# A change to a kernel

A Trainium2 kernel in Tile for eight cores. Each change is traced through the code before it is run; then its result is given, and at the end why.

## The inputs

From the reference program:

~~~python
D_MODEL = 1024
BATCH = 1
SEQ = 1024
DEPTH = 1
HEAD_DIM = 64
MIX_WIDTH = D_MODEL
A_HEADS = (MIX_WIDTH // 2) // HEAD_DIM
A_KV_HEADS = 2
A_GROUP = A_HEADS // A_KV_HEADS
B_HEADS = (MIX_WIDTH // 2) // HEAD_DIM
WINDOW = 128
BLOCK = 128
D_FF = 4 * D_MODEL
EPS = 1e-6
A_Q_W = A_HEADS * HEAD_DIM
A_KV_W = A_KV_HEADS * HEAD_DIM
B_W = B_HEADS * HEAD_DIM
IN_SPLITS = tuple(np.cumsum([A_Q_W, A_KV_W, A_KV_W, B_W, B_W, B_W]).tolist())
IN_WIDTH = A_Q_W + 2 * A_KV_W + 3 * B_W + B_HEADS
kernel_name = "hybrid_swa_sinks_fox_sqrelu"
_drawn_inputs = setup_float32
def setup_float32(seed: int = 0) -> dict:
    key = jax.random.key(0)
    ks = jax.random.split(key, 14)
    f32 = jnp.float32
    x = jax.random.normal(ks[0], (BATCH, SEQ, D_MODEL), f32)
    attn_norm_g = 1.0 + 0.02 * jax.random.normal(ks[1], (D_MODEL,), f32)
    w_in = jax.random.normal(ks[2], (D_MODEL, IN_WIDTH), f32) * D_MODEL ** -0.5
    b_forget = 2.0 + 0.5 * jax.random.normal(ks[3], (B_HEADS,), f32)
    q_norm_a = 1.0 + 0.02 * jax.random.normal(ks[4], (HEAD_DIM,), f32)
    k_norm_a = 1.0 + 0.02 * jax.random.normal(ks[5], (HEAD_DIM,), f32)
    sink_logits = 0.5 * jax.random.normal(ks[6], (A_HEADS,), f32)
    q_norm_b = 1.0 + 0.02 * jax.random.normal(ks[7], (HEAD_DIM,), f32)
    k_norm_b = 1.0 + 0.02 * jax.random.normal(ks[8], (HEAD_DIM,), f32)
    w_out = jax.random.normal(ks[9], (MIX_WIDTH, D_MODEL), f32) * MIX_WIDTH ** -0.5
    mlp_norm_g = 1.0 + 0.02 * jax.random.normal(ks[10], (D_MODEL,), f32)
    w_up = jax.random.normal(ks[11], (D_MODEL, D_FF), f32) * D_MODEL ** -0.5
    w_down = jax.random.normal(ks[12], (D_FF, D_MODEL), f32) * D_FF ** -0.5
    return {"x": x, "attn_norm_g": attn_norm_g, "w_in": w_in, "b_forget": b_forget,
            "q_norm_a": q_norm_a, "k_norm_a": k_norm_a, "sink_logits": sink_logits,
            "q_norm_b": q_norm_b, "k_norm_b": k_norm_b, "w_out": w_out,
            "mlp_norm_g": mlp_norm_g, "w_up": w_up, "w_down": w_down}
def setup_float32(seed=0):
    import zlib
    import numpy as np
    out = dict(_drawn_inputs(seed))
    spreads = {}
    factors = {'attn_norm_g': 4.898,
     'q_norm_a': 8.0,
     'k_norm_a': 8.0,
     'q_norm_b': 8.0,
     'k_norm_b': 8.0,
     'mlp_norm_g': 8.97,
     'sink_logits': 8.0}
    for name, (base, spread) in spreads.items():
        noise = np.random.default_rng([zlib.crc32(name.encode()), seed]).standard_normal(out[name].shape)
        drawn = base * np.exp(spread * noise) if base else spread * noise
        out[name] = __import__('jax').numpy.asarray(drawn.astype(out[name].dtype))
    for name, factor in factors.items():
        out[name] = (out[name] * factor).astype(out[name].dtype)
    return out
def setup_inputs():
    return {k: jnp.asarray(v).astype(jnp.bfloat16) for k, v in setup_float32(0).items()}
~~~

## The kernel

This version passes the check below.

~~~python
import ml_dtypes
import numpy as np
import concourse.bass as bass
import concourse.tile as tile
from concourse import mybir
from concourse.kernels.custom_comms.operand import DstId, get_peer_info, remote_transfer
from concourse.libnrt import PhysicalAddress, logical_to_physical_core_id
F32 = mybir.dt.float32
BF = mybir.dt.bfloat16
FP = mybir.dt.float16
ALU = mybir.AluOpType
ACT = mybir.ActivationFunctionType
AX = mybir.AxisListType
P = 128
NB = 8
GROUPS = [list(range(8))]
TG = [(0, 3), (3, 8)]
NEG = -1.0e30
EPS = 1e-6
MANUAL = {mybir.EngineType.PE, mybir.EngineType.Activation, mybir.EngineType.DVE, mybir.EngineType.Pool}
def input_shard_spec():
    return {}
def core_on_chip(arm, r):
    lg = arm.logical - arm.logical % 8 + r
    return PhysicalAddress.from_phys(logical_to_physical_core_id(lg, arm.node_id_4), node_id=arm.node_id_4)
def split_mask(mask):
    bits = [1 << b for b in range(16) if mask >> b & 1]
    n = len(bits) // 8
    return [sum(bits[g * n : (g + 1) * n]) for g in range(8)]
def tables():
    q = np.arange(P)[:, None]
    k = np.arange(P)[None, :]
    ident = np.eye(P, dtype=np.float32)
    causal = np.where(k <= q, 0.0, NEG).astype(np.float32)
    tri = (q <= k).astype(np.float32)
    ones = np.ones((P, P), np.float32)
    cst = np.concatenate([ident, causal, causal.T, tri, ones], 1)
    ab = np.zeros((8, P, 4 * P), np.float32)
    for h in range(8):
        s = 2.0 ** -(h + 1)
        diag = np.where(k <= q, -s * (q - k), NEG)
        prev = np.where(k > q, -s * (q + P - k), NEG)
        ab[h] = np.concatenate([prev, diag, prev.T, diag.T], 1)
    return cst.astype(ml_dtypes.bfloat16), ab.astype(ml_dtypes.bfloat16)
def kernel(tc, ins, outs):
    nc = tc.nc
    pid_s = nc.sync.partition_id()
    pid_g = nc.gpsimd.partition_id()
    pid_a = nc.scalar.partition_id()
    cst_np, ab_np = tables()
    cst_d = nc.inline_tensor(cst_np, name="cst_tab")
    ab_d = nc.inline_tensor(ab_np, name="ab_tab")
    x = ins["x"][0]
    w_in = ins["w_in"].rearrange("(c p) e -> p c e", p=P)
    w_out = ins["w_out"]
    w_up = ins["w_up"].rearrange("(c p) e -> p c e", p=P)
    w_down = ins["w_down"].rearrange("(c p) e -> p c e", p=P)
    out = outs[0][0]
    nc.scalar.preload_act_table_set("natural_log_exp_and_others")
    from contextlib import ExitStack
    with ExitStack() as st:
        cp = st.enter_context(tc.sbuf_pool(name="const", bufs=1))
        wp = st.enter_context(tc.sbuf_pool(name="wts", bufs=1))
        sp = st.enter_context(tc.sbuf_pool(name="work", bufs=2))
        ps = st.enter_context(tc.psum_pool(name="ps", bufs=1))
        xlo = wp.tile([P, 4, 1024], BF, name="xlo", tag="xlo")
        xhi = wp.tile([P, 4, 1024], BF, name="xhi", tag="wd1_2")
        xT = [(xlo if i < 4 else xhi)[:, i % 4, :].rearrange("p (c t) -> p c t", c=8) for i in range(NB)]
        x0 = cp.tile([P, 1024], BF, name="x0")
        cst = cp.tile([P, 5 * P], BF, name="cst")
        wraw = wp.tile([P, 8, 512], BF, name="wraw", tag="wd1_3")
        g1r = cp.tile([8, P], BF, name="g1r")
        nc.sync.dma_start(out=x0[:], in_=x[0:P, :])
        nc.scalar.dma_start(out=cst[:, 0:P], in_=cst_d[:, 0:P])
        nc.scalar.dma_start(out=g1r[:], in_=ins["attn_norm_g"].rearrange("(c p) -> c p", p=P))
        wslot = wraw[:, :, 0:384].rearrange("p c (g u e) -> p c g u e", g=3, u=2)
        def wload(eng, pid, c0, g, u):
            col = (768 + 512 * g + pid * 64) if u == 0 else (pid * 64 if g == 0 else 384 + 128 * g + (pid // 4) * 64)
            cs = slice(c0, c0 + 4)
            eng.dma_start(out=wslot[:, cs, g, u, :], in_=w_in[:, cs, bass.ds(col, 64)])
        for c0, g in ((0, 0), (0, 1), (4, 0), (4, 1), (4, 2)):
            wload(nc.sync, pid_s, c0, g, 0)
        for c0, g in ((0, 0), (0, 1), (4, 0), (4, 1)):
            wload(nc.scalar, pid_a, c0, g, 1)
        wload(nc.gpsimd, pid_g, 0, 2, 0)
        wload(nc.gpsimd, pid_g, 0, 2, 1)
        nc.gpsimd.dma_start(out=wraw[:, :, 384:385], in_=w_in[:, :, bass.ds(2304 + pid_g, 1)])
        wload(nc.gpsimd, pid_g, 4, 2, 1)
        nc.sync.dma_start_transpose(out=xT[1], in_=x[P : 2 * P, :])
        sb = cp.tile([P, 2], BF, name="sb")
        for o, n in enumerate(("sink_logits", "b_forget")):
            nc.sync.dma_start(
                out=sb[:, o : o + 1],
                in_=ins[n][bass.ds(pid_s, 1)].rearrange("(o f) -> o f", o=1).broadcast_to([P, 1]),
            )
        gq = cp.tile([P, 4, 64], BF, name="gq")
        for o, n in enumerate(("q_norm_b", "q_norm_a", "k_norm_b", "k_norm_a")):
            nc.gpsimd.dma_start(
                out=gq[:, o, :], in_=ins[n].rearrange("(o f) -> o f", o=1).broadcast_to([P, 64])
            )
        nc.sync.dma_start_transpose(out=xT[2], in_=x[2 * P : 3 * P, :])
        nc.sync.dma_start(out=cst[:, P:], in_=cst_d[:, P:])
        abm = cp.tile([P, 4 * P], BF, name="abm")
        nc.sync.dma_start(out=abm[:], in_=ab_d[bass.ds(pid_s, 1), :, :].rearrange("o p f -> (o p) f"))
        for i in range(3, NB):
            nc.sync.dma_start_transpose(out=xT[i], in_=x[i * P : (i + 1) * P, :])
        g2 = cp.tile([P, 8], BF, name="g2")
        nc.sync.dma_start(out=g2[:], in_=ins["mlp_norm_g"].rearrange("(c p) -> p c", p=P))
        xown = cp.tile([P, 1024], BF, name="xown")
        nc.sync.dma_start(
            out=xown[:],
            in_=x.rearrange("(i r a) d -> r i a d", i=8, r=8)[bass.ds(pid_s, 1)].rearrange("o i a d -> (o i) a d"),
        )
        wo = wp.tile([P, 8, 1024], BF, name="wo")
        for j in range(4):
            for z in range(2):
                nc.sync.dma_start(
                    out=wo[64 * z : 64 * z + 64, 2 * j : 2 * j + 2, :],
                    in_=w_out[z * 512 + j * 128 : z * 512 + (j + 1) * 128, :].rearrange("(r p) e -> p r e", p=64),
                )
        wu = [wp.tile([P, 8, 512], BF, name=f"wu{j}", tag=f"wu{j}") for j in range(8)]
        for j in range(8):
            n = 2 if j < 3 else 1
            for c in range(0, 8, n):
                nc.sync.dma_start(
                    out=wu[j][:, c : c + n, :], in_=w_up[:, c : c + n, j * 512 : (j + 1) * 512]
                )
        wd = [[wp.tile([P, 8, 512], BF, name=f"wd{h}_{j}", tag=f"wd{h}_{j}") for j in range(4)] for h in range(2)]
        for h in range(2):
            for j in range(4):
                for c in range(8):
                    nc.sync.dma_start(
                        out=wd[h][j][:, c : c + 1, :],
                        in_=w_down[:, j * 8 + c : j * 8 + c + 1, h * 512 : (h + 1) * 512],
                    )
        man = tc.manual_schedule(engines=MANUAL)
        st.enter_context(man)
        epsb = cp.tile([P, 1], F32, name="epsb")
        nc.vector.memset(epsb[:], EPS)
        onesb = cp.tile([P, 1], BF, name="onesb")
        nc.vector.memset(onesb[:], 1.0)
        qkT = cp.tile([P, 4, 1024], FP, name="qkT")
        vab = cp.tile([P, NB, 2, 65], BF, name="vab")
        nc.vector.memset(vab[:, :, :, 64:65], 1.0)
        tsrc = [cp.tile([P, 4, P], FP, name=f"tsrc{i}") for i in range(3)]
        maug = [cp.tile([P, 2, P], FP, name=f"maug{i}") for i in range(2)]
        es = [cp.tile([P, 2], F32, name=f"es{i}") for i in range(2)]
        for i in range(3):
            nc.vector.memset(tsrc[i][:], 0.0)
            nc.vector.memset(tsrc[i][:, 2:4, 64:65], 64.0)
            nc.vector.memset(tsrc[i][:, 0:1, 65:67], 64.0)
        for i in range(2):
            nc.vector.memset(maug[i][:], 0.0)
            nc.vector.memset(es[i][:], 0.0)
        spsum = cp.tile([P, 1], F32, name="spsum")
        nc.vector.memset(spsum[:], 0.0)
        idb = cst[:, 0:P]
        idf = cp.tile([P, P], FP, name="idf")
        nc.vector.tensor_copy(idf[:], idb)
        g1f = cp.tile([P, 8], F32, name="g1f")
        g1p = ps.tile([P, 8], BF, name="g1p", tag="tq")
        nc.tensor.transpose(g1p[:], g1r[:], idb[0:8, 0:8])
        nc.vector.tensor_copy(g1f[:], g1p[:])
        win = cp.tile([P, 8, 385], FP, name="win", tag="win")
        def scale_win(cs):
            for c in cs:
                if c % 4 < 3:
                    nc.vector.tensor_scalar(
                        out=win[:, c, :], in0=wraw[:, c, 0:385], scalar1=g1f[:, c : c + 1], scalar2=None, op0=ALU.mult
                    )
                else:
                    nc.scalar.activation(
                        out=win[:, c, :], in_=wraw[:, c, 0:385], func=ACT.Copy, scale=g1f[:, c : c + 1]
                    )
        recv = [cp.tile([16 * (b - a), 8, P], BF, name=f"recv{g}") for g, (a, b) in enumerate(TG)]
        S = {}
        R = {}
        def T0():
            tp = ps.tile([P, 8, P], BF, name="tp", tag="tp")
            for c in range(8):
                nc.tensor.transpose(tp[:, c, :], x0[:, c * P : (c + 1) * P], idb)
            warm = ps.tile([P, 4, P], BF, name="warm", tag="tq")
            for k in range(40):
                nc.tensor.transpose(warm[:, k % 4, :], idb, idb)
            nc.vector.tensor_copy(xT[0], tp[:])
        def Tsq(i):
            R["sqx", i] = sqx = sp.tile([P, 8, P], BF, name="sqx", bufs=3)
            (nc.vector if i < 4 else nc.gpsimd).tensor_tensor(out=sqx[:], in0=xT[i], in1=xT[i], op=ALU.mult)
        def J1(i):
            S[i] = {}
            pj = ps.tile([P, 512], F32, name="pj", tag="tp" if i % 2 else "pj")
            S[i]["pj"] = pj
            for c in range(6):
                nc.tensor.matmul(pj[:, 0:385], xT[i][:, c, :], win[:, c, :], start=(c == 0), stop=False)
        def J2(i):
            sqx, pj = R["sqx", i], S[i]["pj"]
            for c in range(6, 8):
                nc.tensor.matmul(pj[:, 0:385], xT[i][:, c, :], win[:, c, :], start=False, stop=(c == 7))
            for c in range(8):
                nc.tensor.matmul(pj[:, 385:386], sqx[:, c, :], onesb[:], start=(c == 0), stop=(c == 7))
        def N1(i):
            b = S[i]
            b["pjs"] = pj = sp.tile([P, 386], F32, name="pjs")
            nc.scalar.copy(pj[:], b["pj"][:, 0:386])
        def N1b(i):
            b = S[i]
            pj = b["pjs"]
            b["r"] = r = sp.tile([P, 1], F32, name="r")
            nc.scalar.activation(out=r[:], in_=pj[:, 385:386], func=ACT.Ln, scale=1.0 / 1024, bias=epsb[:])
            b["sq"] = sq = sp.tile([P, 256], F32, name="sq", bufs=1)
            nc.scalar.activation(out=sq[:], in_=pj[:, 0:256], func=ACT.Square)
            nc.scalar.activation(out=r[:], in_=r[:], func=ACT.Exp, scale=-0.5)
            b["pg"] = pg = sp.tile([P, 256], F32, name="pg", bufs=1)
            nc.gpsimd.tensor_tensor(out=pg[:], in0=pj[:, 0:256], in1=gain[:], op=ALU.mult)
            if i < 4 or i == 7:
                VB(i)
        def VB(i):
            nc.gpsimd.tensor_scalar(
                out=vab[:, i, :, 0:64], in0=S[i]["pjs"][:, 256:384].rearrange("p (g d) -> p g d", g=2),
                scalar1=S[i]["r"][:], scalar2=None, op0=ALU.mult,
            )
        def A1(i):
            b = S[i]
            b["z"] = z = sp.tile([P, 1], F32, name="z")
            nc.scalar.activation(
                out=z[:], in_=b["pjs"][:, 384:385], func=ACT.Identity, scale=b["r"][:], bias=R["sbf"][:, 1:2]
            )
            yield
            b["a"] = a = sp.tile([P, 1], F32, name="a")
            nc.scalar.activation(out=a[:], in_=z[:], func=ACT.Abs)
            yield
            nc.scalar.activation(out=a[:], in_=a[:], func=ACT.Exp, scale=-1.0)
            yield
            nc.scalar.activation(out=a[:], in_=a[:], func=ACT.Ln, bias=1.0)
        def N2(i):
            b = S[i]
            pj = b["pjs"]
            b["v"] = v = sp.tile([P, 1], F32, name="v")
            nc.vector.tensor_scalar(
                out=v[:], in0=pj[:, 385:386], scalar1=64 * EPS / 1024, scalar2=64 * EPS * EPS,
                op0=ALU.mult, op1=ALU.add,
            )
            yield
            b["rs"] = rs = sp.tile([P, 4], F32, name="rs")
            nc.vector.tensor_reduce(
                out=rs[:], in_=b["sq"][:].rearrange("p (g d) -> p g d", g=4), axis=AX.X, op=ALU.add
            )
        def N3(i):
            b = S[i]
            rs = b["rs"]
            nc.scalar.activation(out=rs[:], in_=rs[:], func=ACT.Ln, bias=b["v"][:])
            nc.scalar.activation(out=rs[:], in_=rs[:], func=ACT.Exp, scale=-0.5)
        def TS(i):
            b = S[i]
            rs = b["rs"]
            nc.vector.tensor_tensor(
                out=tsrc[i % 3][:, :, 0:64],
                in0=b["pg"][:].rearrange("p (g d) -> p g d", g=4),
                in1=rs[:].unsqueeze(2).broadcast_to([P, 4, 64]),
                op=ALU.mult,
            )
        def N5(i):
            b = S[i]
            spl = sp.tile([P, 1], F32, name="spl")
            nc.vector.scalar_tensor_tensor(
                out=spl[:], in0=b["z"][:], scalar=0.0, in1=b["a"][:], op0=ALU.min, op1=ALU.subtract
            )
            yield
            hl = R["hl", i]
            nc.vector.tensor_copy(hl[:, 0:1], spl[:])
            yield
            nc.vector.tensor_tensor(out=hl[:, 1:2], in0=spl[:], in1=hl[:, 0:1], op=ALU.subtract)
            R["spl"] = spl
        def H(i):
            if i < NB - 1:
                spl = R["spl"]
                nc.gpsimd.tensor_tensor(out=spsum[:], in0=spsum[:], in1=spl[:], op=ALU.add)
                R["hl", i + 1] = h2 = sp.tile([P, 4], FP, name="hl", bufs=3)
                nc.gpsimd.tensor_copy(h2[:, 2:3], spsum[:])
                nc.gpsimd.tensor_tensor(out=h2[:, 3:4], in0=spsum[:], in1=h2[:, 2:3], op=ALU.subtract)
        def C(i, own=True):
            hl = R["hl", i]
            R["c1"] = c1 = S[i]["pj"][:, 400:401] if own else R["acc"][:, 130:131]
            nc.tensor.matmul(c1, tri, hl[:, 0:1], start=True, stop=False)
            nc.tensor.matmul(c1, tri, hl[:, 1:2], start=False, stop=(i == 0))
            if i > 0:
                nc.tensor.matmul(c1, ones, hl[:, 2:3], start=False, stop=False)
                nc.tensor.matmul(c1, ones, hl[:, 3:4], start=False, stop=True)
        def CE(i):
            c1 = R["c1"]
            ts = tsrc[i % 3]
            nc.vector.tensor_scalar(
                out=ts[:, 2, 65:66], in0=c1, scalar1=-1.0 / 64, scalar2=None, op0=ALU.mult
            )
            yield
            nc.vector.scalar_tensor_tensor(
                out=ts[:, 2, 66:67], in0=c1, scalar=-1.0 / 64, in1=ts[:, 2, 65:66], op0=ALU.mult, op1=ALU.subtract
            )
        def Q(i):
            ts = tsrc[i % 3]
            S[i]["tq"] = tq = ps.tile([P, 4, P], FP, name="tq", tag="tq")
            for s in range(4):
                nc.tensor.transpose(tq[:, s, :], ts[:, s, :], idf[:])
        def QE(i):
            nc.vector.tensor_copy(qkT[0:67, :, i * P : (i + 1) * P], S[i]["tq"][0:67, :, :])
        def chunks(i):
            lo = 0 if i > 0 else 1
            blks = [("A", s) for s in range(lo, 2)] + [("B", j) for j in range(i + 1)]
            return [blks[a : a + 4] for a in range(0, len(blks), 4)], lo
        def S1(i):
            t0 = slice(i * P, (i + 1) * P)
            chs, lo = chunks(i)
            S[i]["s1"] = []
            for ci, ch in enumerate(chs):
                s = ps.tile([P, 512], F32, name="s", tag="s", bufs=4)
                nA = sum(1 for t, _ in ch if t == "A")
                bl = [j for t, j in ch if t == "B"]
                if nA:
                    a0 = (i - 1 + lo) * P
                    nc.tensor.matmul(s[:, 0 : nA * P], idb, abm[:, lo * P : 2 * P], start=True, stop=False)
                    nc.tensor.matmul(
                        s[:, 0 : nA * P], qkT[0:67, 1, t0], qkT[0:67, 3, a0 : (i + 1) * P], start=False, stop=True
                    )
                if bl:
                    b0, b1 = bl[0], bl[-1]
                    has_d = b1 == i
                    nc.tensor.matmul(
                        s[:, nA * P : (nA + len(bl)) * P], qkT[0:67, 0, t0], qkT[0:67, 2, b0 * P : (b1 + 1) * P],
                        start=True, stop=not has_d,
                    )
                    if has_d:
                        e = nA + len(bl)
                        nc.tensor.matmul(
                            s[:, (e - 1) * P : e * P], idb, cmask[:, 0:P], start=False, stop=True
                        )
                S[i]["s1"].append((s, nA, len(bl)))
        def MAX(i):
            S[i]["mx"] = mx = sp.tile([P, 4], F32, name="mx")
            nb = 0
            for s, nA, nB in S[i]["s1"]:
                if nA == nB:
                    nc.vector.reduce_max(
                        mx[:, 0:2], s[:, 0 : (nA + nB) * P].rearrange("p (g f) -> p g f", g=2), axis=AX.X
                    )
                    nb += 1
                else:
                    if nA:
                        nc.vector.reduce_max(mx[:, 0:1], s[:, 0 : nA * P], axis=AX.X)
                    if nB:
                        nb += 1
                        nc.vector.reduce_max(mx[:, nb : nb + 1], s[:, nA * P : (nA + nB) * P], axis=AX.X)
                S[i]["nb"] = nb
                yield
        def MX(i):
            mx, nb = S[i]["mx"], S[i]["nb"]
            mg = maug[i % 2]
            if nb > 1:
                nc.vector.reduce_max(mx[:, 1:2], mx[:, 1 : nb + 1], axis=AX.X)
            yield
            nc.vector.tensor_scalar(
                out=mg[:, 1, 64:65], in0=mx[:, 0:1], scalar1=R["sbf"][:, 0:1], scalar2=-1.0 / 64, op0=ALU.max, op1=ALU.mult
            )
            yield
            nc.vector.tensor_scalar(
                out=mg[:, 0, 64:65], in0=mx[:, 1:2], scalar1=-1.0 / 64, scalar2=None, op0=ALU.mult
            )
        def ES(i):
            nc.scalar.activation(
                out=es[i % 2][:, 0:1], in_=maug[i % 2][:, 1, 64:65], func=ACT.Exp, scale=64.0, bias=R["sbf"][:, 0:1]
            )
        def M(i, tag="s", bufs=4):
            tm = ps.tile([P, 2, P], FP, name="tm", tag=tag, bufs=bufs)
            for s in range(2):
                nc.tensor.transpose(tm[:, s, :], maug[i % 2][:, s, :], idf[:])
            nc.scalar.copy(qkT[64:65, 0:2, i * P : (i + 1) * P], tm[64:65, :, :])
        def S2(i):
            t0 = slice(i * P, (i + 1) * P)
            chs, lo = chunks(i)
            S[i]["p"] = {}
            S[i]["s2"] = []
            for ci, ch in enumerate(chs):
                if i == 5 and ci == 1:
                    s = ps.tile([P, 4, P], F32, name="s2", tag="acc")
                else:
                    s = ps.tile([P, 4, P], F32, name="s2", tag="s", bufs=4)
                for b, (t, j) in enumerate(ch):
                    if t == "A":
                        kb = i - 1 + j
                        nc.tensor.matmul(
                            s[:, b, :], idb, abm[:, (2 + j) * P : (3 + j) * P], start=True, stop=False
                        )
                        nc.tensor.matmul(
                            s[:, b, :], qkT[0:67, 3, kb * P : (kb + 1) * P], qkT[0:67, 1, t0], start=False, stop=True
                        )
                    else:
                        nc.tensor.matmul(
                            s[:, b, :], qkT[0:67, 2, j * P : (j + 1) * P], qkT[0:67, 0, t0], start=True, stop=(j < i)
                        )
                        if j == i:
                            nc.tensor.matmul(s[:, b, :], idb, cmask[:, P : 2 * P], start=False, stop=True)
                S[i]["s2"].append((s, ch))
        def EXs(i):
            for ci in range(len(S[i]["s2"])):
                EX(i, ci)
                yield
        def EX(i, ci):
            s, ch = S[i]["s2"][ci]
            p = sp.tile([P, 4, P], BF, name="p", bufs=5)
            nc.scalar.activation(out=p[:, 0 : len(ch), :], in_=s[:, 0 : len(ch), :], func=ACT.Exp)
            for b, tj in enumerate(ch):
                S[i]["p"][tj] = p[:, b, :]
        def PV(i):
            lo = 0 if i > 0 else 1
            pt = S[i]["p"]
            S[i]["acc"] = acc = R["acc"][:, 0:130].rearrange("p (g d) -> p g d", g=2)
            for s in range(lo, 2):
                nc.tensor.matmul(acc[:, 0, :], pt["A", s], vab[:, i - 1 + s, 1, :], start=(s == lo), stop=(s == 1))
            for j in range(i + 1):
                nc.tensor.matmul(acc[:, 1, :], pt["B", j], vab[:, j, 0, :], start=(j == 0), stop=(j == i))
        def PN(i):
            acc = S[i]["acc"]
            den = sp.tile([P, 2], F32, name="den")
            nc.vector.tensor_tensor(out=den[:], in0=acc[:, :, 64], in1=es[i % 2][:], op=ALU.add)
            yield
            nc.vector.reciprocal(den[:], den[:])
            yield
            mix = sp.tile([P, 2, 64], BF, name="mix")
            nc.vector.tensor_tensor(
                out=mix[:], in0=acc[:, :, 0:64], in1=den[:].unsqueeze(2).broadcast_to([P, 2, 64]), op=ALU.mult
            )
            S[i] = dict(mix=mix)
        def OPT(g):
            n = 16 * (TG[g][1] - TG[g][0])
            rT = ps.tile([P, 8, n], BF, name="rT", tag="tq")
            for r in range(8):
                nc.tensor.transpose(rT[:, r, :], recv[g][:, r, :], idb[0:n, 0:n])
            mT = sp.tile([P, 8, n], BF, name=f"mT{g}", tag="mT")
            yield
            if g == 0:
                nc.scalar.copy(mT[:], rT[:])
            else:
                nc.vector.tensor_copy(mT[:], rT[:])
            R["mT", g] = mT
            yield
        def OP(g, z, parts, tag, bufs=1, evac=True, mid=False):
            mT = R["mT", g]
            hs = slice(TG[g][0] * 16, TG[g][1] * 16)
            nt = hs.stop - hs.start
            n = 8 // parts
            po = ps.tile([P, n, nt], F32, name="po", tag=tag, bufs=bufs)
            cs = slice(z * n, z * n + n)
            for c in range(n):
                w = slice((z * n + c) * P, (z * n + c + 1) * P)
                nc.tensor.matmul(po[:, c, :], xown[:, w], idb[:, hs], start=True, stop=False)
                for r in range(8):
                    nc.tensor.matmul(po[:, c, :], wo[:, r, w], mT[:, r, :], start=False, stop=(r == 7))
                if mid and 2 * c + 2 == n:
                    yield
            if not evac:
                yield
            nc.vector.tensor_tensor(
                out=R["hT"][:, cs, hs], in0=po[:], in1=R["g2f"][:, cs].unsqueeze(2).broadcast_to([P, n, nt]),
                op=ALU.mult,
            )
            yield
            nc.scalar.copy(R["x1T"][:, cs, hs], po[:])
            nc.scalar.activation(out=R["sqT"][:, cs, hs], in_=po[:], func=ACT.Square)
        def U(g, j, tag, pool=False, bufs=1):
            hs = slice(TG[g][0] * 16, TG[g][1] * 16)
            nt = hs.stop - hs.start
            pu = ps.tile([P, 4, nt], F32, name="pu", tag=tag, bufs=bufs)
            for f in range(4):
                for c in range(8):
                    nc.tensor.matmul(
                        pu[:, f, :], wu[j][:, c, f * P : (f + 1) * P], R["hT"][:, c, hs],
                        start=(c == 0), stop=(c == 7),
                    )
                if f < 3:
                    yield
            rl = sp.tile([P, 4, nt], F32, name="rl", tag="rl", bufs=2)
            nc.scalar.activation(out=rl[:], in_=pu[:], func=ACT.Relu)
            hd = R["hid"][:, j, :, hs]
            if pool:
                nc.gpsimd.tensor_tensor(out=hd, in0=rl[:], in1=rl[:], op=ALU.mult)
            else:
                nc.vector.scalar_tensor_tensor(
                    out=hd, in0=pu[:], scalar=0.0, in1=rl[:], op0=ALU.max, op1=ALU.mult
                )
            yield
        def X1a(h):
            if h == 0:
                R["xt"] = ps.tile([P, 8, P], BF, name="xt", tag="tq")
                R["ssp"] = ps.tile([P, 512], F32, name="ssp", tag="acc")
            for c in range(4 * h, 4 * h + 4):
                nc.tensor.transpose(R["xt"][:, c, :], R["x1T"][:, c, :], idb)
            for c in range(4 * h, 4 * h + 4):
                nc.tensor.matmul(R["ssp"][:, 0:1], R["sqT"][:, c, :], onesb[:], start=(c == 0), stop=(c == 7))
        def X1():
            R["tail"] = tail = wp.tile([P, 8, 1024], BF, name="tail", tag="wo")
            nc.vector.tensor_copy(tail[:, 0, :], R["xt"][:].rearrange("p c d -> p (c d)"))
            r2 = sp.tile([P, 1], F32, name="r2")
            nc.vector.tensor_scalar(
                out=r2[:], in0=R["ssp"][:, 0:1], scalar1=1.0 / 1024, scalar2=EPS, op0=ALU.mult, op1=ALU.add
            )
            nc.vector.reciprocal(r2[:], r2[:])
            R["r2"] = r2
        def send(i):
            mix = S[i]["mix"]
            g = next(k for k, (a, b) in enumerate(TG) if a <= i < b)
            a, b = TG[g]
            cc = R["cc"]
            incs[g] += cc.remote_dma_broadcast_einops(
                recv[g][16 * (i - a) : 16 * (i - a) + 16, :, :],
                mix[:].rearrange("p g d -> p (g d)"),
                remote_sem=cc.sems[g],
                rearrange="R (S a) f -> S a R f",
            )
        def arrive(g):
            cc = R["cc"]
            cc.wait_inc(cc.sems[g], incs[g], acquire=[recv[g][:]])
        def weave(*gens):
            gens = [g for g in gens if g is not None]
            while gens:
                gens = [g for g in gens if next(g, gens) is None]
        utags = ["tp", "pj", "tp", "tq", "pj", "s", "tp", "pj"]
        def U0(j):
            tag = utags[j] if j < 8 else utags[j % 2]
            return U(j // 8, j % 8, tag, pool=j < 3, bufs=4 if tag == "s" else 1)
        if True:
            with ExitStack() as est:
                incs = [0, 0]
                T0()
                Tsq(0)
                scale_win(range(8))
                cmask = cst[:, P : 3 * P]
                tro = cp.tile([P, 2 * P], FP, name="tro")
                tri = tro[:, 0:P]
                ones = tro[:, P : 2 * P]
                R["sbf"] = sbf = cp.tile([P, 2], F32, name="sbf")
                g2f = cp.tile([P, 8], F32, name="g2f")
                gain = cp.tile([P, 256], F32, name="gain")
                nc.gpsimd.memset(gain[:, 128:256], 1.0)
                nc.gpsimd.tensor_tensor(
                    out=gain[:, 0:128].rearrange("p (g d) -> p g d", g=2),
                    in0=gq[:, 0:2, :], in1=gq[:, 2:4, :], op=ALU.mult,
                )
                nc.gpsimd.tensor_scalar(
                    out=gain[:, 0:128], in0=gain[:, 0:128], scalar1=8.0, scalar2=None, op0=ALU.mult
                )
                def banks(tag="acc"):
                    R["acc"] = ps.tile([P, 512], F32, name="acc", tag=tag)
                def quarters():
                    for j in range(16):
                        yield from U0(j)
                fq = quarters()
                def fill(n):
                    for _ in range(n):
                        next(fq)
                R["hl", 0] = sp.tile([P, 4], FP, name="hl", bufs=3)
                ok = lambda i: 0 <= i < NB
                for s in range(NB):
                    if s == 4:
                        cc = R["cc"] = est.enter_context(
                            tc.collective(replica_groups=GROUPS, shared_outs=[r[:] for r in recv], sems=2)
                        )
                    if s == 2:
                        banks()
                        J1(s)
                        J2(s)
                        N3(1)
                        weave(N5(1))
                        H(1)
                    if ok(s - 2):
                        Q(s - 2)
                        QE(s - 2)
                    if s == 3:
                        Tsq(4)
                    if ok(s - 1) and s != 2:
                        N3(s - 1)
                    pn = 4 < s < 8
                    weave(N5(s - 1) if ok(s - 1) and s != 2 else None, PN(s - 5) if pn else None)
                    if pn:
                        send(s - 5)
                    if ok(s - 1) and s != 2:
                        H(s - 1)
                    if s > 4:
                        VB(s - 1)
                    if ok(s - 3):
                        ES(s - 3)
                    if ok(s - 1):
                        TS(s - 1)
                    if s != 2:
                        banks()
                        J1(s)
                        if s == 0:
                            Tsq(1)
                            nc.vector.tensor_copy(sbf[:], sb[:])
                            nc.vector.tensor_copy(tro[:], cst[:, 3 * P : 5 * P])
                        J2(s)
                    if 3 < s < NB - 1:
                        Tsq(s + 1)
                    if ok(s - 3):
                        M(s - 3)
                    if ok(s - 1):
                        C(s - 1, s > 3)
                        weave(CE(s - 1))
                    if 0 < s < 3:
                        Tsq(s + 1)
                    N1(s)
                    N1b(s)
                    if ok(s - 2):
                        S1(s - 2)
                        mx = MAX(s - 2)
                        if s == 7:
                            Q(6)
                            next(mx)
                            QE(6)
                        weave(mx)
                    if ok(s - 3):
                        S2(s - 3)
                    weave(EXs(s - 3) if ok(s - 3) else None, A1(s))
                    weave(MX(s - 2) if ok(s - 2) else None, N2(s))
                    if s == 4:
                        nc.vector.tensor_copy(g2f[:], g2[:])
                    if ok(s - 4):
                        PV(s - 4)
                mid = cp.tile([P, 3, 1024], BF, name="mid", tag="win")
                R["hT"] = mid[:, 0, :].rearrange("p (c t) -> p c t", c=8)
                R["x1T"] = mid[:, 1, :].rearrange("p (c t) -> p c t", c=8)
                R["sqT"] = mid[:, 2, :].rearrange("p (c t) -> p c t", c=8)
                R["hid"] = wp.tile([P, 8, 4, P], BF, name="hid", tag="xlo")
                R["g2f"] = g2f
                S1(6)
                arrive(0)
                op0 = OPT(0)
                next(op0)
                banks("pj")
                PV(4)
                N3(7)
                weave(N5(7), PN(3))
                send(3)
                M(5, "tp", 1)
                ES(5)
                next(op0)
                TS(7)
                C(7, False)
                weave(CE(7))
                m6 = MAX(6)
                next(m6)
                S2(5)
                weave(EXs(5))
                Q(7)
                QE(7)
                next(m6)
                oa = OP(0, 0, 2, "tp", evac=False)
                next(oa)
                weave(m6)
                S1(7)
                weave(MX(6))
                next(oa)
                ob = OP(0, 1, 2, "s", 4, evac=False, mid=True)
                next(ob)
                M(6, "tq", 1)
                next(ob)
                m7 = MAX(7)
                next(m7)
                banks("acc")
                PV(5)
                next(m7)
                S2(6)
                next(m7)
                weave(PN(4))
                send(4)
                weave(oa, EXs(6))
                ES(6)
                next(ob)
                weave(MX(7))
                fill(4)
                weave(PN(5))
                send(5)
                M(7, "tq", 1)
                ES(7)
                banks("acc")
                PV(6)
                fill(2)
                S2(7)
                weave(EXs(7), ob)
                weave(PN(6))
                send(6)
                fill(6)
                banks("acc")
                PV(7)
                weave(PN(7))
                send(7)
                arrive(1)
                fill(14)
                weave(OPT(1))
                fill(4)
                weave(OP(1, 0, 2, "s", 4))
                weave(OP(1, 1, 2, "s", 4))
                fill(2)
                X1a(0)
                for j in range(8):
                    fill(4)
                    if j == 1:
                        X1a(1)
                        X1()
            tail = R["tail"]
            every = [wp.tile([P, 2, 8, 256], BF, name=f"every{h}", tag=f"wu{h}") for h in range(2)]
            for e in every:
                nc.gpsimd.memset(e[:], 0.0)
            with tc.collective(replica_groups=GROUPS, shared_outs=[e[:] for e in every], sems=4) as c2:
                for q in range(4):
                    yq = tail[:, 1, q * 256 : (q + 1) * 256]
                    parts = [(0, 256)] if q < 3 else [(0, 128), (128, 256)]
                    for a, b in parts:
                        pd = ps.tile([P, 512], F32, name="pd", tag="s", bufs=4)
                        for fb in range(32):
                            nc.tensor.matmul(
                                pd[:, a:b],
                                R["hid"][:, fb // 4, fb % 4, :],
                                wd[q // 2][fb // 8][:, fb % 8, (q % 2) * 256 + a : (q % 2) * 256 + b],
                                start=(fb == 0), stop=(fb == 31),
                            )
                        nc.vector.scalar_tensor_tensor(
                            out=yq[:, a:b], in0=pd[:, a:b], scalar=R["r2"][:],
                            in1=tail[:, 0, q * 256 + a : q * 256 + b], op0=ALU.mult, op1=ALU.add,
                        )
                    ev = every[q // 2][:, q % 2]
                    for arm in tc.SwitchCoreId([mybir.EngineType.Pool]):
                        rank = arm.logical % 8
                        base = core_on_chip(arm, 0)
                        peer = get_peer_info(arm.pa, base)
                        masks = split_mask(peer.peer_dma_mask)
                        c2.remote_dma_fused([
                            remote_transfer(
                                dst_ids=[DstId(rid=peer.peer_routing_id, pnc=peer.peer_pid)],
                                dma_engine_mask=masks[i],
                                remote_sem=c2.sems[q].sem,
                                src=yq[16 * i : 16 * i + 16, :],
                                dst=ev[16 * rank : 16 * rank + 16, i, :],
                            )
                            for i in range(8)
                        ])
                        if rank == 0:
                            n = 0
                            for r in range(8):
                                n += bin(get_peer_info(core_on_chip(arm, r), base).peer_dma_mask).count("1")
                            c2.wait_inc(c2.sems[q], n, acquire=[ev])
        ov = out.rearrange("(i p) d -> p i d", i=8)
        for q in range(4):
            nc.sync.dma_start(out=ov[:, :, q * 256 : (q + 1) * 256], in_=every[q // 2][:, q % 2])
~~~

## The check

Each version is built for the chip and then run in the instruction-level simulator with its race detector on. The run must end, and the outputs must be finite and agree with the reference within bounds. A version can fail by a data race, a semaphore race, a deadlock, NaN or inf, wrong values, a read of memory that it has not written, or a refusal by the build. The simulator fills memory that was never written with NaN and refuses most reads of bytes that still belong to an earlier tile. Tile gives a tile its slot at its first write; tiles of one tag take their slots in the order in which the code first writes them, while other ready work may be reordered; a deadlock over slots is found when the kernel is built.

## Change 1, to the kernel above

~~~diff
--- before.py
+++ after.py
@@ -175,6 +175,7 @@
         recv = [cp.tile([16 * (b - a), 8, P], BF, name=f"recv{g}") for g, (a, b) in enumerate(TG)]
         S = {}
         R = {}
+        sqs = [wp.tile([P, 4, 1024], BF, name=f"sqs{k}", tag=f"wd1_{k}") for k in range(2)]
         def T0():
             tp = ps.tile([P, 8, P], BF, name="tp", tag="tp")
             for c in range(8):
@@ -184,8 +185,8 @@
                 nc.tensor.transpose(warm[:, k % 4, :], idb, idb)
             nc.vector.tensor_copy(xT[0], tp[:])
         def Tsq(i):
-            R["sqx", i] = sqx = sp.tile([P, 8, P], BF, name="sqx", bufs=3)
-            (nc.vector if i < 4 else nc.gpsimd).tensor_tensor(out=sqx[:], in0=xT[i], in1=xT[i], op=ALU.mult)
+            R["sqx", i] = sqx = sqs[i // 4][:, i % 4, :].rearrange("p (c t) -> p c t", c=8)
+            (nc.vector if i < 6 else nc.gpsimd).tensor_tensor(out=sqx, in0=xT[i], in1=xT[i], op=ALU.mult)
         def J1(i):
             S[i] = {}
             pj = ps.tile([P, 512], F32, name="pj", tag="tp" if i % 2 else "pj")
@@ -573,8 +574,8 @@
                     if ok(s - 2):
                         Q(s - 2)
                         QE(s - 2)
-                    if s == 3:
-                        Tsq(4)
+                    if 3 <= s < 5:
+                        Tsq(s + 3)
                     if ok(s - 1) and s != 2:
                         N3(s - 1)
                     pn = 4 < s < 8
@@ -597,15 +598,15 @@
                             nc.vector.tensor_copy(sbf[:], sb[:])
                             nc.vector.tensor_copy(tro[:], cst[:, 3 * P : 5 * P])
                         J2(s)
-                    if 3 < s < NB - 1:
-                        Tsq(s + 1)
                     if ok(s - 3):
                         M(s - 3)
                     if ok(s - 1):
                         C(s - 1, s > 3)
                         weave(CE(s - 1))
-                    if 0 < s < 3:
-                        Tsq(s + 1)
+                    if s == 1:
+                        Tsq(3)
+                    if s == 2:
+                        Tsq(5)
                     N1(s)
                     N1b(s)
                     if ok(s - 2):
@@ -620,6 +621,10 @@
                         S2(s - 3)
                     weave(EXs(s - 3) if ok(s - 3) else None, A1(s))
                     weave(MX(s - 2) if ok(s - 2) else None, N2(s))
+                    if s == 0:
+                        Tsq(2)
+                    if s == 1:
+                        Tsq(4)
                     if s == 4:
                         nc.vector.tensor_copy(g2f[:], g2[:])
                     if ok(s - 4):
~~~

### Trace

**Step 1. The hunks in order.**
- Hunk 1 adds `sqs`, two tiles of `[P, 4, 1024]` BF from pool `wp` (bufs=1), with tags `wd1_0` and `wd1_1`.
- Hunk 2 makes `Tsq(i)` write `sqs[i // 4][:, i % 4, :]` in place of a rotating `sp` tile, and puts i = 4, 5 on `nc.vector`.
- Hunk 3 replaces `Tsq(4)` at s == 3 by `Tsq(s + 3)` at s = 3, 4.
- Hunk 4 removes the `Tsq(s + 1)` lines and adds `Tsq(3)` at s == 1 and `Tsq(5)` at s == 2.
- Hunk 5 adds `Tsq(2)` at s == 0 and `Tsq(4)` at s == 1, after the `weave(MX..., N2(s))` line.
- No PSUM tag and no hand-made semaphore is touched.

**Step 2. Shapes and space.** `sqs[k]` takes 4 × 1024 × 2 = 8192 bytes per partition. The other tiles of those tags are `wd[1][0]` and `wd[1][1]`, `[P, 8, 512]` BF, also 8 × 512 × 2 = 8192 bytes. The slots do not grow. The old `sqx` held three buffers of 2048 bytes in `sp`, and these go away. Space shrinks by 6144 bytes, so no capacity refusal arises.

**Step 3. Is the new operand legal?** `sqs[i // 4][:, i % 4, :].rearrange("p (c t) -> p c t", c=8)` gives `[128, 8, 128]`, the same form that `xT[i]` already has. `out=sqx` passes that view directly, and `J2` uses `sqx[:, c, :]` as a `[128, 128]` stationary operand. Inputs and output are all BF in SBUF and start at partition 0, so the VectorE and GpSimd forms are both legal. This closes at `sqx = sqs[i // 4][:, i % 4, :]...`.

**Step 4. Is each square issued before its reader?** The Python order is as follows.
- Before the loop: `Tsq(0)`.
- s = 0: `Tsq(1)` between `J1(0)` and `J2(0)`, then `Tsq(2)` at the end.
- s = 1: `J2(1)` reads square 1; then `Tsq(3)` and `Tsq(4)`.
- s = 2: `J2(2)` reads square 2, written in s = 0; then `Tsq(5)`.
- s = 3: `Tsq(6)` ahead of `J2(3)`, which reads square 3.
- s = 4: `Tsq(7)`; `J2(4)` reads square 4, from s = 1.
- s = 5, 6, 7: `J2` reads squares 5, 6, 7, from s = 2, 3, 4.

Every index 0..7 is written exactly once and before its read. `R["sqx", i]` is keyed by i, so no name goes stale. Eight separate column ranges mean that no square overwrites another. Values and coverage hold.

**Step 5. Are the sources there?** `xT[0]` is written in `T0` by `nc.vector.tensor_copy(xT[0], tp[:])`. The others come from `nc.sync.dma_start_transpose` for i = 1..7, issued earlier in the code. Moving `Tsq(4)` and `Tsq(5)` to VectorE in s = 1 and 2 makes VectorE wait for xT[4] and xT[5] sooner. Those DMAs wait on nothing that VectorE produces at that point: `xhi` is the first-written tile of tag `wd1_2`. That part costs time only.

**Step 6. Who owns the slots of tags `wd1_0` and `wd1_1` when `Tsq(0)` writes?** The pool has `bufs=1`, so each tag has one slot. Its two tiles take it in the order in which the code first writes them; where `tile()` is called does not count.
- `wd[1][0]` and `wd[1][1]` are first written by the loop `for h in range(2): for j in range(4): for c in range(8): nc.sync.dma_start(out=wd[h][j][:, c : c + 1, :], ...)`. That loop stands above `man = tc.manual_schedule(engines=MANUAL)`.
- `sqs[0]` is first written by `Tsq(0)`, called after `T0()`, far below. `sqs[1]` is first written by `Tsq(4)` in s = 1.

So in code order `wd[1][0]` precedes `sqs[0]` on `wd1_0`, and `wd[1][1]` precedes `sqs[1]` on `wd1_1`. The weight tile takes the slot, and the square must wait for its release.

**Step 7. Do the other shared tags run the same way round?** `xhi` (tag `wd1_2`) is written by the transposes for i = 4..7, and `wraw` (tag `wd1_3`) by the `wload` calls. Both stand before the `w_down` loop, so there the temporary owns the slot first and the weight DMA waits for it. `hid` on `xlo` and `tail` on `wo` are written after their tags' first tiles have been consumed. The new pairs are reversed: the early temporary comes second.

**Step 8. When would `wd[1][0]` be released?** Its readers are the matmuls in `for q in range(4)`, with `wd[q // 2][fb // 8]`. For q = 2 and q = 3, fb = 0..7 selects `wd[1][0]`, and fb = 8..15 selects `wd[1][1]`. The release therefore depends on q = 3, near the end of the TensorE stream.

**Step 9. Can those matmuls finish without `sqs[0]`?** TensorE is in `MANUAL`, so its order is the written one. `J2(0)` has `nc.tensor.matmul(pj[:, 385:386], sqx[:, c, :], onesb[:], ...)`, which reads square 0 and stands long before the q loop. The data lead the same way: `N1(0)` copies `pj[:, 0:386]`, block 0's normalisation, attention, `mix` and the first transfer follow, then `hT` and `hid`, and `hid` is the stationary operand of the down matmuls. The cycle is:
- `Tsq(0)` waits for the release of `wd[1][0]`;
- that release waits for the q = 3 matmuls;
- those wait behind `J2(0)`;
- `J2(0)` waits for `Tsq(0)`.

VectorE is also manual, so `scale_win` and everything after `Tsq(0)` stand behind the blocked write.

**Step 10. Could reordering of ready work rescue it?** The sync engine is absent from `MANUAL`, so its DMAs may move among other work. First writes within one tag still keep code order, which puts the `wd[1][0]` DMA ahead of `Tsq(0)` on every schedule. That DMA needs no earlier tenant to leave, since nothing before it writes tag `wd1_0`. The cycle is independent of timing.

**Step 11. Remaining places.** Without the cycle, `sqs[1]`, read by `J2(4)`, would meet the same one through `Tsq(4)` and `wd[1][1]`. `Tsq(6)` and `Tsq(7)` on GpSimd write slices disjoint from those of `Tsq(4)` and `Tsq(5)`, and Tile orders the readers. `hl`, `spsum` and the collectives are unchanged, so no wait has lost its increment.

**Step 12. Weighing.** Shapes, operand rules, coverage and read order hold. The certain fault is the slot order on `wd1_0`: the weight is first written above the square, and its release depends on the square. It is met at `Tsq(0)`, before any value exists that could differ, and it should surface as a deadlock over slots when the kernel is built.

Verdict before the run: it deadlocks (chance of passing: 4 in 100).

### Result

The version deadlocked.

~~~text
concourse.bass_interp.DeadlockException: Deadlock detected!
Tile sqs0_338 (needed by I-391, InstTensorTensor from kernel.py::189) is waiting for a slot of tag 'wd1_0' of pool 'wts' (bufs=1); all of that tag's slots are held by wd1_0_230.
Tile wd1_2_232 (needed by I-282, InstDMACopy from kernel.py::132) is waiting for a slot of tag 'wd1_2' (without tag= or offset=, a tile's tag is its name) of pool 'wts' (bufs=1); all of that tag's slots are held by xhi_114.
Tile wd1_3_233 (needed by I-290, InstDMACopy from kernel.py::132) is waiting for a slot of tag 'wd1_3' (without tag= or offset=, a tile's tag is its name) of pool 'wts' (bufs=1); all of that tag's slots are held by wraw_117.
If the tiles on a line above must be live at the same time, raise bufs= for their tag or give some of them another tag.
Core 0, ins I-392, InstTensorScalarPtr from kernel.py::168 deadlocked waiting for instruction I-391, InstTensorTensor from kernel.py::189 to start in instruction I-392
Core 0, ins I-393, InstTensorScalarPtr from kernel.py::168 deadlocked waiting for instruction I-392, InstTensorScalarPtr from kernel.py::168 to start in instruction I-393
Core 0, ins I-394, InstTensorScalarPtr from kernel.py::168 deadlocked waiting for instruction I-393, InstTensorScalarPtr from kernel.py::168 to start in instruction I-394
Core 0, ins I-410, InstMatmult from kernel.py::195 deadlocked waiting for instruction I-392, InstTensorScalarPtr from kernel.py::168 to complete in instruction I-410
Core 0, ins I-411, InstMatmult from kernel.py::195 deadlocked waiting for instruction I-393, InstTensorScalarPtr from kernel.py::168 to complete in instruction I-411
Core 0, ins I-411, InstMatmult from kernel.py::195 deadlocked waiting for instruction I-410, InstMatmult from kernel.py::195 to start in instruction I-411
Core 0, ins I-412, InstMatmult from kernels/tile_own_d1196479f9
~~~

## Trying a fix

Step 6 found this fault: the message's sqs0_338, needed by I-391, the multiply of Tsq(0), waits on wd1_0_230, which is wd[1][0]. Step 11's pair, sqs[1] on wd1_1, needs the same cure: each square's first write must precede the weight load of its tag.

~~~diff
--- before.py
+++ after.py
@@ -127,5 +127,5 @@
                 )
         wd = [[wp.tile([P, 8, 512], BF, name=f"wd{h}_{j}", tag=f"wd{h}_{j}") for j in range(4)] for h in range(2)]
-        for h in range(2):
+        def wdload(h):
             for j in range(4):
                 for c in range(8):
@@ -134,4 +134,5 @@
                         in_=w_down[:, j * 8 + c : j * 8 + c + 1, h * 512 : (h + 1) * 512],
                     )
+        wdload(0)
         man = tc.manual_schedule(engines=MANUAL)
         st.enter_context(man)
@@ -626,4 +627,5 @@
                     if s == 1:
                         Tsq(4)
+                        wdload(1)
                     if s == 4:
                         nc.vector.tensor_copy(g2f[:], g2[:])
~~~

Tsq(0) and Tsq(4) now take wd1_0 and wd1_1 first. The loads of wd[1][0] and wd[1][1] wait for the readers in J2(3) and J2(7), which need no w_down data, so the order is acyclic. All 32 loads of h = 1 remain, and no slot grows. The new risk is that they are traced inside the manual schedule; sync is outside MANUAL, and the output DMAs already stand there, so this weighs little. Chance of passing: 90 in 100.

The patched version passed the check.

The build now orders every instruction and the check passes, which confirms the slot order; the patched version was not run on a chip. The patch cures the fault and keeps the squares in the weight slots. The cause's "each square's first write must precede" is too strong: only each `sqs` tile's first write must, and `Tsq(5)` to `Tsq(7)` follow `wdload(1)`. Loads of `wd[1][2]` and `wd[1][3]` moved too; moving just the other two was not tried.

## Why change 1 failed

The rule that decides is the check's own statement: a tile gets its slot at its first write, and tiles of one tag are first written in code order. With `bufs=1` the second tile waits for the first one's release. Before the change the squares were `sqx` tiles of pool `sp`, which shared no tag with a weight.

On a chip. The build stops while the instructions are being ordered, so no program exists and nothing reaches a chip.

The trace in hindsight. The trace's forecast was right, and by the real cause. Step 6 decided it, and steps 8 and 9 closed the cycle.

Step 9 is false in one place: "`scale_win` and everything after `Tsq(0)` stand behind the blocked write". For c = 3 and 7 `scale_win` uses `nc.scalar.activation`; the six others are on VectorE. The message shows TensorE stopped already at I-410, a `J1` matmul, earlier than the `J2(0)` read that the trace used; both lie on the stuck path.

Step 11's second cycle, `Tsq(4)` against `wd[1][1]`, was not run by itself and is absent from the patched version, where `wdload(1)` follows `Tsq(4)`.

To carry over. When a change lets a tile share a one-slot tag with a tile that is consumed later, a weight or any other, compare the places of their first writes, not of their `tile()` calls. The tile that must be consumed first has to be written first in the code, otherwise its writer waits for a release that depends on it.
